# A change to a kernel

A Trainium2 kernel in raw Bass. Each change is traced through the code before it is run; then its result is given, and at the end why.

## The inputs

From the reference program:

~~~python
D_MODEL = 1024
BATCH = 1
SEQ = 512
DEPTH = 2
CHUNK = 64
N_META = 16
N_MIXERS = 2
D_FF = 4 * D_MODEL
EPS = 1e-6
M_HEADS = 8
M_DQK = D_MODEL // (2 * M_HEADS)
M_DV = D_MODEL // M_HEADS
M_QK = M_HEADS * M_DQK
M_V = M_HEADS * M_DV
M_IN = 2 * M_QK + 2 * M_V + 2 * M_HEADS
M_CHUNK = 64
A_HEADS = 8
A_DH = D_MODEL // (2 * A_HEADS)
A_DV = 2 * A_DH
Q_BLOCK = 128
SUBLN_EPS = 1e-5
N_MLSTM = (DEPTH + 1) // 2
N_DIFF = DEPTH // 2
kernel_name = "hybrid_mlstm_diffattn_stream_encoder"
_drawn_inputs = setup_inputs
def setup_inputs(seed: int = 0) -> dict:
    key = jax.random.key(seed)
    ks = jax.random.split(key, 16)
    nrm = jax.random.normal
    f32 = jnp.float32
    x = nrm(ks[0], (BATCH, SEQ, D_MODEL), f32)
    meta_tokens = nrm(ks[1], (N_META, D_MODEL), f32)
    norm_gains = 1.0 + 0.02 * nrm(ks[2], (DEPTH, 2, D_MODEL), f32)
    mlstm_w_in = nrm(ks[3], (N_MLSTM, D_MODEL, M_IN), f32) * D_MODEL ** -0.5
    ig_bias = 0.1 * nrm(ks[4], (N_MLSTM, M_HEADS), f32)
    fg_bias = jnp.linspace(3.0, 6.0, M_HEADS, dtype=f32)[None, :] + 0.1 * nrm(ks[5], (N_MLSTM, M_HEADS), f32)
    mlstm_b_gate = jnp.concatenate([ig_bias, fg_bias], axis=-1)
    mlstm_head_gain = 1.0 + 0.02 * nrm(ks[6], (N_MLSTM, M_V), f32)
    mlstm_w_out = nrm(ks[7], (N_MLSTM, M_V, D_MODEL), f32) * M_V ** -0.5
    diff_w_in = nrm(ks[8], (N_DIFF, D_MODEL, 3 * D_MODEL), f32) * D_MODEL ** -0.5
    diff_lambda = 0.1 * nrm(ks[9], (N_DIFF, 4, A_DH), f32)
    diff_head_gain = 1.0 + 0.02 * nrm(ks[10], (N_DIFF, A_HEADS * A_DV), f32)
    diff_w_out = nrm(ks[11], (N_DIFF, A_HEADS * A_DV, D_MODEL), f32) * (A_HEADS * A_DV) ** -0.5
    mlp_w_up = nrm(ks[12], (DEPTH, D_MODEL, D_FF), f32) * D_MODEL ** -0.5
    mlp_w_down = nrm(ks[13], (DEPTH, D_FF, D_MODEL), f32) * D_FF ** -0.5
    final_gain = 1.0 + 0.02 * nrm(ks[14], (D_MODEL,), f32)
    return {"x": x, "meta_tokens": meta_tokens, "norm_gains": norm_gains,
            "mlstm_w_in": mlstm_w_in, "mlstm_b_gate": mlstm_b_gate,
            "mlstm_head_gain": mlstm_head_gain, "mlstm_w_out": mlstm_w_out,
            "diff_w_in": diff_w_in, "diff_lambda": diff_lambda,
            "diff_head_gain": diff_head_gain, "diff_w_out": diff_w_out,
            "mlp_w_up": mlp_w_up, "mlp_w_down": mlp_w_down, "final_gain": final_gain}
def setup_inputs(seed=0):
    import zlib
    import numpy as np
    out = dict(_drawn_inputs(seed))
    spreads = {}
    factors = {'mlstm_head_gain': 5.08, 'diff_lambda': 8.0, 'diff_head_gain': 7.245, 'final_gain': 2.853}
    for name, (base, spread) in spreads.items():
        noise = np.random.default_rng([zlib.crc32(name.encode()), seed]).standard_normal(out[name].shape)
        drawn = base * np.exp(spread * noise) if base else spread * noise
        out[name] = __import__('jax').numpy.asarray(drawn.astype(out[name].dtype))
    for name, factor in factors.items():
        out[name] = (out[name] * factor).astype(out[name].dtype)
    return out
~~~

## The kernel

This version passes the check below. Parts that the changes do not touch are left out, as marked.

~~~python
from contextlib import ExitStack
import math
import concourse.bass as bass
from concourse import mybir
ALU = mybir.AluOpType
ACT = mybir.ActivationFunctionType
AX = mybir.AxisListType
F32 = mybir.dt.float32
F32R = mybir.dt.float32r
BF16 = mybir.dt.bfloat16
ds = bass.ds
P = 128
# ... lines 13 to 15 left out
T = NMETA + X
HALF = T // 2
CB = D // P
FF = 4096
GROUPS = FF // D
HEADS = 8
# ... lines 22 to 56 left out
SLOT = {"A11": 0, "A12": 1, "S2": 2, "S3": 3, "S1": 4, "S4": 5, "A22": 6}
# ... lines 58 to 63 left out
ALL = [(0, HALF), (HALF, HALF)]
# ... lines 65 to 67 left out
QSPLIT = 256
PIECES = [(0, 0, 256, B_S0, 0), (1, 128, 256, B_S0, 256),
# ... lines 70 to 72 left out
DCOL = [sum(q[2] - q[1] for q in PIECES[:n]) for n in range(len(PIECES) + 1)]
DW = DCOL[-1]
D_FULL = DCOL[-2]
# ... lines 76 to 96 left out
def exists(h):
    return not isinstance(h, int) or 0 <= h < HEADS
def program(nc, a, out):
    with ExitStack() as ctx:
# ... lines 101 to 125 left out
        tbuf = new("tbuf", [P, T])
        abuf_at = cursor[0]
        abuf = new("abuf", [P, T])
        acc = new("acc", [P, T])
        rb = new("rb", [P, T])
        ident = new("ident", [P, P])
        ones_r = new("ones_r", [P, P], F32R)
        ones = ones_r[:, :].bitcast(F32)
# ... lines 134 to 137 left out
        bias_i = new("bias_i", [HEADS, 1])
        bias_f = new("bias_f", [64, 1])
# ... lines 140 to 150 left out
        qkf, vf0, nf = (place(n, [P, T], F32, w0, limit) for n in ("qkf", "vf0", "nf"))
        sqh, sql = (place(n, [P, T], F32R, w0, limit) for n in ("sqh", "sql"))
        dmat = place("dmat", [P, DW], F32, w0, limit)
# ... lines 154 to 158 left out
        ks, qhs, qls, vh, vl, of, mbc, nmbc = (
# ... lines 160 to 170 left out
        for half, at in ((0, r0), (1, w0)):
# ... lines 172 to 178 left out
        t1 = place("t1", [P, HALF], F32, w0, limit)
# ... lines 180 to 182 left out
        gx, gabs, gexp, gln, glf, gone = (place(n, [64, T], F32, w0, a_end)
                                          for n in ("gx", "gabs", "gexp", "gln", "glf", "gone"))
        gi, gb, gu, gm, gnm = (place(n, [HEADS, T], F32, w0, a_end) for n in ("gi", "gb", "gu", "gm", "gnm"))
# ... lines 186 to 221 left out
        ps = ctx.enter_context(nc.psum_tensor("ps", [P, 8, 512], F32))
        gate_rows = nc.dram_tensor("gate_rows", [2 * HEADS, T], F32).ap()
        def sem(name):
            return ctx.enter_context(nc.semaphore(name))
        def sems(names):
            return [sem(n) for n in names.split()]
        raw_in = [sem(f"raw_in{i}") for i in range(RAW)]
        mrow_in = [sem(f"mrow_in{i}") for i in range(2)]
        nrow_in = [sem(f"nrow_in{i}") for i in range(2)]
        small_in, gains_in, more_in, meta_come, lamv_in, m_sent, nm_sent, out_sent = sems("small_in gains_in more_in meta_come lamv_in m_sent nm_sent out_sent")
        ones_made, consts, ident_made, gain_t, gain_rd, gw_zero, gwh_done, gw_ready = sems(
            "ones_made consts ident_made gain_t gain_rd gw_zero gwh_done gw_ready")
        x_t, hx_rd, meta_t0, hm_rd, ym_made, ym_hi, ym_lo = sems("x_t hx_rd meta_t0 hm_rd ym_made ym_hi ym_lo")
        split_hi, split_lo, unit_done, evac = sems("split_hi split_lo unit_done evac")
        h_ready, yh_done, y_ready, sq_done, acc_done, sum_done, ln_done, rb_ready = sems(
            "h_ready yh_done y_ready sq_done acc_done sum_done ln_done rb_ready")
        sqa_done, ah_done, a_ready = sems("sqa_done ah_done a_ready")
# ... lines 239 to 245 stand in the diff
            "stack_hi stack_lo v_t dexp dready emn_done")
        s_done, p_ready, pv_done, den_done, num_rd, den_sq, x_rd, ssq_done, t_rd = sems(
            "s_done p_ready pv_done den_done num_rd den_sq x_rd ssq_done t_rd")
        dsum_first, dsum_done, dsh_done, dsl_done = sems("dsum_first dsum_done dsh_done dsl_done")
        lsig, w_done, hln_done, e_done, rs_rd, z_mul, zh_rd, z_ready = sems(
            "lsig w_done hln_done e_done rs_rd z_mul zh_rd z_ready")
# ... lines 252 to 254 left out
        qhi_done, qlo_done, khi_done, klo_done, v_t1, vt_rd1, meta_t, meta_rd = sems(
            "qhi_done qlo_done khi_done klo_done v_t1 vt_rd1 meta_t meta_rd")
        pv_done1, pv_sq1, pv_rd1, ssq_done1, hln_done1, rs_rd1, z_mul1, zh_rd1 = sems(
# ... lines 258 to 261 left out
        rden_rd, e1_rd, attn_rd, at_t, at_rd, atl_rd = sems("rden_rd e1_rd attn_rd at_t at_rd atl_rd")
        mask_base, mask_half, mask_made, qm_done, vtl_rd1, metal_rd, vm_rd1, vm_dup, meta_dup = sems(
            "mask_base mask_half mask_made qm_done vtl_rd1 metal_rd vm_rd1 vm_dup meta_dup")
        lam_dve, lam_act = sems("lam_dve lam_act")
        hg_done, fsum, fln, frs, fmul_act, fmul_dve = sems("hg_done fsum fln frs fmul_act fmul_dve")
# ... lines 267 to 271 left out
        def halves(t):
            return t.rearrange("p (s n) -> p s n", s=2)
# ... lines 274 to 305 left out
        def _(sp):
# ... lines 307 to 312 left out
            sp.dma_start(bias_i[:, :], bg[0:HEADS, :]).then_inc(small_in, 16)
            sp.dma_start(bias_f[FG_ROW:FG_ROW + HEADS, :], bg[HEADS:2 * HEADS, :]).then_inc(small_in, 16)
            load_x(1)
            def load(slot, src, split=None):
                if split is not None:
                    sp.wait_ge(split_lo, split)
                sp.dma_start(raw[:, slot, :, :], src).then_inc(raw_in[slot], 16)
            def load_unit(slot, src, split):
                sp.wait_ge(split_lo, split)
# ... lines 322 to 325 left out
            def head0(h, split):
                for j in range(3):
                    if split is not None:
                        sp.wait_ge(split_lo, split + j)
# ... lines 330 to 376 left out
        def _(pool):
            nc.gpsimd.memset(ones, 1.0).then_inc(ones_made, 1)
            pool.wait_ge(ones_made, 1)
            nc.gpsimd.affine_select(out=ident[:, :], in_=ones, compare_op=ALU.is_equal, fill=0.0, base=0,
                                    pattern=[[-1, P]], channel_multiplier=1).then_inc(ident_made, 1)
            nc.gpsimd.memset(gwh[:, :, :].bitcast(F32), 0.0).then_inc(gw_zero, 1)
            nc.gpsimd.memset(gwl[:, :, :].bitcast(F32), 0.0).then_inc(gw_zero, 1)
            nc.gpsimd.memset(eps_d[:, :], EPS).then_inc(consts, 1)
            nc.gpsimd.memset(eps_s[:, :], SUBLN_EPS).then_inc(consts, 1)
            nc.gpsimd.memset(head_mean[:, :].bitcast(F32), 1.0 / P).then_inc(consts, 1)
            pool.wait_ge(consts, 3)
# ... lines 388 to 405 stand in the diff
                pool.dma_start(nmbc[p][:, :], gate_rows[ds(n + HEADS, 1), :].broadcast_to([P, T])).then_inc(nrow_in[p], 16)
            def step0(hd, par, pair):
# ... lines 408 to 414 stand in the diff
                        blk = dmat[0:w, c0:c0 + w]
                        last = nc.gpsimd.affine_select(out=blk, in_=blk, compare_op=ALU.is_ge, fill=0.0, base=0,
                                                       pattern=[[1, w]], channel_multiplier=-1)
# ... lines 418 to 423 stand in the diff
            for hd in range(-2, HEADS):
                step0(hd, hd % 2, hd // 2)
            pool.wait_ge(z_ready, HEADS)
            pool.dma_start(lamv[:, :, :], a["diff_lambda"][0:1].broadcast_to([P, 4, DQK])).then_inc(lamv_in, 16)
            pool.wait_ge(m_done, DONE[PAIRS - 5, "A22"])
# ... lines 429 to 452 left out
            with pool.Fori(0, HEADS - 1) as i:
                pool.wait_ge(sq_hi1, i + 1)
                nc.gpsimd.tensor_tensor(sql1[:, :], abuf[:, NMETA:T], sqh1[:, :].bitcast(F32),
                                        ALU.subtract).then_inc(sq_lo1, 1)
        @block.scalar
        def _(act):
            def copy(o, i, scale=1.0):
                return nc.scalar.activation(o, i, ACT.Copy, scale=scale)
            def split(u, k, layer):
                if k % 2 == 0:
                    o = u - (U_OUT0, U_OUT1)[layer]
                    act.wait_ge(raw_in[k // 2], 32 * layer + 16 + 16 * (o == 6) if k == 2 else 16 * layer + 16)
                wait(act, unit_done, u - RING + 1)
                copy(wh[:, k, :, :], raw[:, k // 2, :, P * (k % 2):P * (k % 2) + P]).then_inc(split_hi, 1)
            def split_unit(u, j, layer, head):
                act.wait_ge(unit_in[j], head * 16 + (CAME[layer][j] + 1) * 16)
                if layer == 0 and j == 0:
                    act.wait_ge(half_in, head * 16 + 16)
                wait(act, unit_done, u - 2)
                copy(wh[:, j, :, :], raw[:, j // 2, :, P * (j % 2):P * (j % 2) + P]).then_inc(split_hi, 1)
            def norm_prep(n, b, spans):
                t0 = spans[0][0]
                copy(yh[:, b, t0:T], h[:, b, t0:T], gains[:, 8 * n + b:8 * n + b + 1]).then_inc(yh_done, 1)
                act.wait_ge(acc_done, 8 * n + b)
                nc.scalar.activation(abuf[:, t0:T], h[:, b, t0:T], ACT.Square).then_inc(sq_done, 1)
            def norm_factor(n, spans, bank=B_SUM):
                act.wait_ge(sum_done, n + 1)
                src = ps[:, bank:bank + 2, 0:HALF] if len(spans) == 2 else ps[:, bank, 0:X]
                nc.scalar.activation(tokens(rb[:, :], spans), src, ACT.Ln, bias=eps_d[:, 0:1], scale=1.0 / D).then_inc(ln_done, 1)
                act.wait_ge(ln_done, n + 1)
                nc.scalar.activation(tokens(rb[:, :], spans), tokens(rb[:, :], spans), ACT.Exp, scale=-0.5).then_inc(rb_ready, 1)
# ... lines 484 to 493 left out
            for c in range(CB):
# ... lines 495 to 498 left out
                    copy(yh[:, :, 0:NMETA], ym[:, :, :]).then_inc(ym_hi, 1)
                wait(act, acc_done, c - 1)
                nc.scalar.activation((tbuf if c % 2 else abuf)[:, :], h[:, c, :], ACT.Square).then_inc(sq_done, 1)
                if c in (0, 2):
                    split_unit(c // 2, c // 2, 0, 0)
# ... lines 504 to 521 stand in the diff
                act.wait_ge(nrow_in[1 - par], pair * 16 + 16 * (par + 1))
                nc.scalar.activation(nmbc[1 - par][:, :], nmbc[1 - par][:, :], ACT.Exp, scale=2.0).then_inc(emn_done, 1)
            def step0(hd, par, pair):
                n1, nxt = hd + 1, exists(hd + 1)
                first = isinstance(hd, int) and hd < 0
                if exists(hd):
                    wait(act, pv_done, hd)
                    for n, (c0, c1) in enumerate(P_CUTS):
                        act.wait_ge(p_done, hd * len(P_CUTS) + (n + 1))
                        rows = 16 if c0 == D_FULL else P
                        copy(phi[0:rows, c0:c1], dmat[0:rows, c0:c1]).then_inc(ph_done, 1)
                if nxt and not first:
                    split_unit(n1 * 3 + 2, 2, 0, n1)
# ... lines 535 to 537 left out
                if exists(hd):
                    act.wait_ge(evac, hd * 3 + 3)
                    wait(act, w_done, hd)
                    nc.scalar.activation(tbuf[:, :], of[par][:, :], ACT.Abs).then_inc(lsig, 1)
                    act.wait_ge(lsig, hd * 3 + 1)
                    nc.scalar.activation(tbuf[:, :], tbuf[:, :], ACT.Exp, scale=-1.0).then_inc(lsig, 1)
                    act.wait_ge(lsig, hd * 3 + 2)
                    nc.scalar.activation(tbuf[:, :], tbuf[:, :], ACT.Ln, bias=1.0).then_inc(lsig, 1)
                if nxt:
                    act.wait_ge(evac, n1 * 3 + 1)
                    wait(act, s_done, hd)
                    copy(ks[1 - par][0:64, :], qkf[64:128, :])
# ... lines 550 to 555 stand in the diff
                        copy(gains[:, 32:56], ps[:, B_SUM, 64:88]).then_inc(ucol_rd, 1)
                if exists(hd):
                    act.wait_ge(pv_done, hd + 1)
                    wait(act, z_ready, hd)
                    wait(act, ssq_done, hd)
                    for b, t0, t1 in ((B_ND, 0, QSPLIT), (B_ND + 1, QSPLIT, T)):
                        copy(nf[:, t0:t1], ps[:, b, 0:t1 - t0], gains[:, ds(hd + 32, 1)])
                        last = nc.scalar.activation(abuf[:, t0:t1], ps[:, b, 0:t1 - t0], ACT.Square)
# ... lines 564 to 566 left out
                if nxt and not first:
                    decays(n1, par, pair)
                if exists(hd):
                    act.wait_ge(den_done, hd + 1)
                    nc.scalar.activation(acc[:, 0:QSPLIT], ps[:, B_ND, 0:QSPLIT], ACT.Square)
                    nc.scalar.activation(acc[:, QSPLIT:T], ps[:, B_ND + 1, 0:T - QSPLIT], ACT.Square).then_inc(den_sq, 1)
# ... lines 573 to 583 stand in the diff
                    if not nxt:
                        split(U_OUT0 + 3, 3, 0)
                    act.wait_ge(e_done, hd + 1)
                    nc.scalar.activation(acc[:, :], acc[:, :], ACT.Exp).then_inc(rs_rd, 1)
                if nxt:
                    act.wait_ge(v_t, n1 + 1)
                    wait(act, pv_done, hd)
# ... lines 591 to 599 stand in the diff
                    copy(ah[:, ds(hd, 1), :].rearrange("p o t -> p (o t)"), nf[:, :]).then_inc(zh_rd, 1)
            heads_loop(act, 1, step0, tail=0)
            def plain_hi(layer, i, m):
                act.wait_ge(m_raw[i % 2], 16 * (PAIRS // 2 * layer + i // 2 + 1))
                if i >= 2:
                    act.wait_ge(m_done, layer * N_DONE + last_plain_use(i, m))
# ... lines 606 to 608 left out
            def out_product(layer, base, n, spans):
                for k in range(8):
                    if k < 4:
                        split(base + k + 4, k, layer)
                    elif k < 6:
# ... lines 614 to 618 left out
            def mlp(layer, spans):
# ... lines 620 to 622 left out
                def form_hi(i, group):
                    act.wait_ge(s_made, 4 * (ranks + RANK[i] - 1) + (3 if group == "S23" else 4))
                    act.wait_ge(m_done, items + last_use(i, "S3" if group == "S23" else "S4"))
                    rows = slice(8, 16) if group == "S23" else slice(16, 24)
                    copy(hi[1 - i % 2][:, rows, :], lof[1 - i % 2][:, rows, :]).then_inc(m_hi, 1)
# ... lines 628 to 634 left out
                def snap(i):
                    act.wait_ge(m_done, items + DONE[i, "A11"])
                    wait(act, c_done, 7 * (ranks + RANK[i] - 1) - 7 + SUMS["U2"])
                    copy(t1[:, 0:w], ps[:, bank_of(i, "A11"), 0:w]).then_inc(t1_done, 1)
# ... lines 639 to 652 left out
                def last_down(i, m):
# ... lines 654 to 657 left out
                    else:
                        wait(act, acc_done, 32 + k)
                        nc.scalar.activation(abuf[:, NMETA:T], h[:, k, NMETA:T], ACT.Square).then_inc(sq_done, 1)
# ... lines 661 to 717 left out
            nc.scalar.activation(lam[:, 2:4], lam[:, 0:2], ACT.Exp).then_inc(lam_act, 1)
# ... lines 719 to 747 left out
            def step1(hd, par, pair):
# ... lines 749 to 776 left out
                if exists(hd - 1):
# ... lines 778 to 781 left out
                    wait(act, z_ready, hd + (HEADS - 1))
# ... lines 783 to 785 left out
                if exists(n1):
                    act.wait_ge(evac, n1 * 3 + (U_IN1 + 1))
# ... lines 788 to 804 left out
                if exists(n1):
                    act.wait_ge(evac, n1 * 3 + (U_IN1 + 2))
# ... lines 807 to 813 left out
                if exists(hd - 1):
                    act.wait_ge(ssq_done1, hd)
                    nc.scalar.activation(acc[:, NMETA:T], ps[:, B_PV1, :], ACT.Ln, bias=eps_s[:, 0:1]).then_inc(hln_done1, 1)
                    act.wait_ge(hln_done1, hd)
                    nc.scalar.activation(acc[:, NMETA:T], acc[:, NMETA:T], ACT.Exp, scale=-0.5).then_inc(rs_rd1, 1)
# ... lines 819 to 826 left out
            nc.scalar.activation(lam[:, 0:4], ps[:, 0, 0:4], ACT.Ln, bias=eps_d[:, 0:1], scale=1.0 / D).then_inc(fln, 1)
            act.wait_ge(fln, 1)
            nc.scalar.activation(lam[:, 0:4], lam[:, 0:4], ACT.Exp, scale=-0.5).then_inc(frs, 1)
# ... lines 830 to 834 left out
        def _(dve):
            V = nc.vector
            def split(u, k):
                dve.wait_ge(split_hi, u + 1)
                V.tensor_tensor(wl[:, k, :, :], raw[:, k // 2, :, P * (k % 2):P * (k % 2) + P],
                                wh[:, k, :, :].bitcast(F32), ALU.subtract).then_inc(split_lo, 1)
            def norm_prep(n, b, spans):
                t0 = spans[0][0]
                dve.wait_ge(yh_done, 8 * n + b + 1)
                V.scalar_tensor_tensor(yl[:, b, t0:T], h[:, b, t0:T], gains[:, 8 * n + b:8 * n + b + 1],
                                       yh[:, b, t0:T].bitcast(F32), ALU.mult, ALU.subtract).then_inc(y_ready, 1)
                dve.wait_ge(sq_done, 8 * n + b + 1)
                if b == 0:
                    V.tensor_copy(acc[:, t0:T], abuf[:, t0:T]).then_inc(acc_done, 1)
                else:
                    dve.wait_ge(acc_done, 8 * n + b)
                    V.tensor_tensor(acc[:, t0:T], acc[:, t0:T], abuf[:, t0:T], ALU.add).then_inc(acc_done, 1)
            def scaled(u, k, spans, dest, src=None):
                dve.wait_ge(unit_done, u + 1)
                V.tensor_tensor(tokens(dest, spans), src or banks(k, spans), tokens(rb[:, :], spans), ALU.mult).then_inc(evac, 1)
# ... lines 855 to 862 left out
            V.tensor_tensor(ym[:, :, :], h[:, :, 0:NMETA],
                            gains[:, 0:CB].rearrange("p (c o) -> p c o", o=1).broadcast_to([P, CB, NMETA]),
                            ALU.mult).then_inc(ym_made, 1)
# ... lines 866 to 869 left out
            V.tensor_copy(gwh[:, :, FG_ROW:FG_ROW + HEADS], graw[:, :, HEADS:2 * HEADS]).then_inc(gwh_done, 1)
            dve.wait_ge(gwh_done, 1)
            V.tensor_tensor(gwl[:, :, 0:HEADS], graw[:, :, 0:HEADS], gwh[:, :, 0:HEADS].bitcast(F32), ALU.subtract)
            V.tensor_tensor(gwl[:, :, FG_ROW:FG_ROW + HEADS], graw[:, :, HEADS:2 * HEADS],
                            gwh[:, :, FG_ROW:FG_ROW + HEADS].bitcast(F32), ALU.subtract).then_inc(gw_ready, 1)
            dve.wait_ge(ym_hi, 1)
            V.tensor_tensor(yl[:, :, 0:NMETA], ym[:, :, :], yh[:, :, 0:NMETA].bitcast(F32), ALU.subtract).then_inc(ym_lo, 1)
            def low(c):
                dve.wait_ge(yh_done, c + 1)
                V.scalar_tensor_tensor(yl[:, c, NMETA:T], ps[:, 4 + c % 2, :], gains[:, c:c + 1], yh[:, c, NMETA:T].bitcast(F32),
                                       ALU.mult, ALU.subtract).then_inc(y_ready, 1)
            for c in range(0, CB, 2):
                low(c)
                low(c + 1)
                if c in (0, 4):
                    split(c // 4, c // 4)
# ... lines 886 to 913 stand in the diff
            def column_sums(hd):
                d = dsum
                at = lambda n: dmat[:, DCOL[n]:DCOL[n + 1]]
                wait(dve, den_done, hd)
                V.tensor_tensor(d[:, 128:256], dmat[:, 128:256], at(1), ALU.add)
                V.tensor_copy(d[:, 0:128], dmat[:, 0:128])
                V.tensor_tensor(d[:, 256:528], at(2), at(4), ALU.add).then_inc(dsum_first, 1)
                dve.wait_ge(dsum_first, hd * 3 + 1)
                V.tensor_tensor(d[:, 256:528], d[:, 256:528], at(5), ALU.add).then_inc(dsum_first, 1)
                dve.wait_ge(dsum_first, hd * 3 + 2)
                V.tensor_tensor(d[:, 384:528], d[:, 384:528], at(3), ALU.add).then_inc(dsum_first, 1)
                dve.wait_ge(dsum_first, hd * 3 + 3)
                V.tensor_tensor(d[0:16, 512:528], d[0:16, 512:528], dmat[0:16, D_FULL:DW], ALU.add).then_inc(dsum_done, 1)
            def step0(hd, par, pair):
                n1, nxt = hd + 1, exists(hd + 1)
                first = isinstance(hd, int) and hd < 0
                if exists(hd):
# ... lines 931 to 938 left out
                    V.scalar_tensor_tensor(dm[0:16, D_FULL:DW], ps[0:16, B_S0 + 3, 272:288], SCORE_SCALE,
                                           dm[0:16, D_FULL:DW], ALU.mult, ALU.mult).then_inc(p_done, 1)
                    wait(dve, pv_done, hd)
                    for n, (c0, c1) in enumerate(P_CUTS):
                        rows = 16 if c0 == D_FULL else P
                        dve.wait_ge(ph_done, hd * len(P_CUTS) + (n + 1))
                        last = V.tensor_tensor(plo[0:rows, c0:c1], dm[0:rows, c0:c1],
                                               phi[0:rows, c0:c1].bitcast(F32), ALU.subtract)
                    last.then_inc(p_ready, 1)
                    column_sums(hd)
                    if nxt:
                        scaled(n1 * 3, 0, ALL, qkf[:, :])
                        split(n1 * 3 + 2, 2)
                    dve.wait_ge(dsh_done, hd + 1)
# ... lines 953 to 968 stand in the diff
                if nxt and not first:
                    wait(dve, v_t, n1)
                    scaled(n1 * 3 + 1, 1, ALL, vf0[:, :])
                if exists(hd):
# ... lines 973 to 981 stand in the diff
                    dve.wait_ge(x_rd, hd + 1)
                    V.scalar_tensor_tensor(acc[:, 0:QSPLIT], acc[:, 0:QSPLIT], EPS, ps[:, B_ND, 0:QSPLIT],
                                           ALU.mult, ALU.add)
                    V.scalar_tensor_tensor(acc[:, QSPLIT:T], acc[:, QSPLIT:T], EPS, ps[:, B_ND + 1, 0:T - QSPLIT],
                                           ALU.mult, ALU.add).then_inc(t_rd, 1)
                if nxt and not first:
                    split(n1 * 3 + 4, 1)
                if exists(hd):
                    dve.wait_ge(hln_done, hd + 1)
                    dve.wait_ge(w_done, hd + 1)
                    V.scalar_tensor_tensor(acc[:, :], acc[:, :], -0.5, of[par][:, :], ALU.mult, ALU.add).then_inc(e_done, 1)
                    if not nxt:
                        split(U_OUT0 + 3, 3)
# ... lines 995 to 1001 stand in the diff
                    V.tensor_tensor(nf[:, :], nf[:, :], acc[:, :], ALU.mult).then_inc(z_mul, 1)
                if nxt:
                    dve.wait_ge(vh_done, n1 + 1)
                    V.tensor_tensor(vl[1 - par][:, 0:4, :], ps[:, B_ND, :].rearrange("p (s e) -> p s e", e=P),
                                    vh[1 - par][:, 0:4, :].bitcast(F32), ALU.subtract)
                    V.tensor_tensor(vl[1 - par][0:16, 4, :], ps[0:16, B_ND + 1, 0:P],
                                    vh[1 - par][0:16, 4, :].bitcast(F32), ALU.subtract).then_inc(vl_done, 1)
                if exists(hd):
                    dve.wait_ge(zh_rd, hd + 1)
                    V.tensor_tensor(blk(al, hd), nf[:, :], blk(ah, hd).bitcast(F32), ALU.subtract).then_inc(z_ready, 1)
            heads_loop(dve, 1, step0, tail=0)
            def residual(u, k, b, spans, ready=None, src=None):
                dve.wait_ge(unit_done, u + 1)
                ins = V.tensor_tensor(tokens(h[:, b, :], spans), src or banks(k, spans), tokens(h[:, b, :], spans), ALU.add)
                ins.then_inc(evac, 1)
                if ready is not None:
                    dve.wait_ge(evac, u + 1)
                    V.nop().then_inc(h_ready, 1)
            def plain_lo(layer, i, m):
                dve.wait_ge(m_hi, layer * N_READY + READY[i, m])
                V.tensor_tensor(lo[1 - i % 2][:, slots(i, m), :], raw[:, i % 2, :, P * m:P * m + P],
                                hi[1 - i % 2][:, slots(i, m), :].bitcast(F32), ALU.subtract).then_inc(m_lo, 1)
# ... lines 1024 to 1031 left out
            def mlp(layer, spans):
# ... lines 1033 to 1050 left out
                def form_lo(i, group):
                    dve.wait_ge(s_made, 4 * (ranks + RANK[i]))
                    dve.wait_ge(m_hi, layer * N_READY + READY[i, group])
                    rows = slice(8, 16) if group == "S23" else slice(16, 24)
                    V.tensor_tensor(lo[1 - i % 2][:, rows, :], lof[1 - i % 2][:, rows, :],
                                    hi[1 - i % 2][:, rows, :].bitcast(F32), ALU.subtract).then_inc(m_lo, 1)
                def natural_lo(i, both):
                    dve.wait_ge(m_hi, layer * N_READY + READY[i, "A1" if both else "A22"])
                    rows, src = (slice(0, 8), raw[:, i % 2, :, 0:P]) if both else (slice(24, 28), raw[:, i % 2, 4:8, P:2 * P])
                    V.tensor_tensor(lo[1 - i % 2][:, rows, :], src, hi[1 - i % 2][:, rows, :].bitcast(F32),
                                    ALU.subtract).then_inc(m_lo, 1)
                def block_of(i, m):
                    return 8 * (4 * layer + i // 8) + 2 * (i % 8) + m
                def total(i, name):
                    base = 7 * (ranks + RANK[i] - 1)
                    p = lambda product: ps[:, bank_of(i, product), 0:w]
                    first, second = slice(t0, mid), slice(mid, T)
# ... lines 1068 to 1095 left out
                    V.tensor_tensor(o, x, y, ALU.add).then_inc(c_done, 1)
                def act_lo(i, m):
                    b, k = block_of(i, m), 2 * (i % 8) + m
                    dve.wait_ge(ah_done, b + 1)
                    V.tensor_tensor(al[:, k, t0:T], ab[m][:, t0:T], ah[:, k, t0:T].bitcast(F32), ALU.subtract).then_inc(a_ready, 1)
                def evacuate(i, m):
                    dve.wait_ge(m_done, items + DONE[i, m])
                    src = plain_out(layer, i, m)
                    if is_up(i):
# ... lines 1105 to 1107 left out
                        V.scalar_tensor_tensor(tokens(tb[m][:, :], spans), src, 0.0, tokens(rb[:, :], spans),
                                               ALU.max, ALU.mult).then_inc(m_evac, 1)
                        return
                    k = 2 * (i % 8) + m - 8
                    V.tensor_tensor(tokens(h[:, k, :], spans), src, tokens(h[:, k, :], spans), ALU.add).then_inc(m_evac, 1)
                    if i >= PAIRS - 4:
# ... lines 1114 to 1117 left out
                        else:
                            dve.wait_ge(sq_done, 32 + k + 1)
                            if k == 0:
                                V.tensor_copy(acc[:, NMETA:T], abuf[:, NMETA:T]).then_inc(acc_done, 1)
                            else:
                                dve.wait_ge(acc_done, 32 + k)
                                V.tensor_tensor(acc[:, NMETA:T], acc[:, NMETA:T], abuf[:, NMETA:T], ALU.add).then_inc(acc_done, 1)
                def scaled_y(b0):
                    dve.wait_ge(unit_done, (U_OUT0, U_OUT1)[layer] + 8)
                    dve.wait_ge(evac, (U_OUT0, U_OUT1)[layer] + 8)
                    dve.wait_ge(rb_ready, norm + 1)
                    for b in range(b0, b0 + 4):
                        V.scalar_tensor_tensor(yn[b // 2][:, b % 2, t0:T], h[:, b, t0:T], gain(b), rb[:, t0:T],
                                               ALU.mult, ALU.mult).then_inc(yn_done, 1)
# ... lines 1132 to 1278 left out
            def step1(hd, par, pair):
# ... lines 1280 to 1326 left out
                if isinstance(hd, int) and hd == HEADS:
                    dve.wait_ge(sq_hi1, HEADS)
                    V.tensor_tensor(sql1[:, :], abuf[:, NMETA:T], sqh1[:, :].bitcast(F32), ALU.subtract).then_inc(sq_lo1, 1)
                if exists(hd - 1):
                    dve.wait_ge(rs_rd1, hd)
                    V.tensor_tensor(zf[:, :], zf[:, :], acc[:, NMETA:T], ALU.mult).then_inc(z_mul1, 1)
# ... lines 1333 to 1347 left out
            for i in range(4):
                dve.wait_ge(out_t[1], i + 1)
                V.tensor_scalar(fin[:, i, X:D], ps[:, OUT_BANKS[i][1], :], lam[:, i:i + 1], None, ALU.mult).then_inc(fmul_dve, 1)
        @block.tensor
        def _(pe):
            mm = nc.tensor.matmul
            def blocks(u, slot, mh, ml, spans, bank, free, kb0=0, kb1=CB, block_wait=None):
                if kb0 == 0:
                    pe.wait_ge(split_lo, u + 1)
                    wait(pe, evac, free)
                for kb in range(kb0, kb1):
                    if block_wait is not None:
                        block_wait(kb)
# ... lines 1361 to 1371 left out
            def mean_squares(n, spans, bank=B_SUM):
                pe.wait_ge(acc_done, 8 * n + 8)
# ... lines 1374 to 1376 left out
            def y_block(n):
                return lambda kb: pe.wait_ge(y_ready, 8 * n + kb + 1)
            def z_block(layer):
                return lambda kb: pe.wait_ge(z_ready, HEADS * layer + kb + 1)
            def part0(n1, j, kb0, kb1):
                first = isinstance(n1, int) and n1 == 0
                if first and j == 2:
                    pe.wait_ge(ln_done, 1)
                bank = 2 * j if first else B_S0 if j == 1 else 0
                blocks(n1 * 3 + j, j, yh, yl, ALL, bank, 0 if first else n1 * 3 + min(j, 1), kb0, kb1)
            def out_part0(k, kb0, kb1):
                if kb0 == 0 and k > 0:
                    pe.wait_ge(p_ready, HEADS)
                blocks(U_OUT0 + k, k, ah, al, ALL, 2 * k, U_OUT0, kb0, kb1, z_block(0))
            def weighted(par, passes, done):
                seen = set()
                for n, (j, t0, t1, _, _) in enumerate(PIECES):
                    rows = TILES0[j][1]
                    b, c = (B_ND, t0) if t1 <= QSPLIT else (B_ND + 1, t0 - QSPLIT)
                    for i, (what, lo) in enumerate(passes):
# ... lines 1397 to 1399 left out
                        seen.add(b)
                last.then_inc(done, 1)
            def step0(hd, par, pair):
                n1, nxt = hd + 1, exists(hd + 1)
                first = isinstance(hd, int) and hd < 0
                if exists(hd):
                    pe.wait_ge(stack_lo, hd + 1)
                    wait(pe, p_ready, hd)
                    if isinstance(hd, int) and hd == 0:
                        pe.wait_ge(evac, 3)
                        pe.wait_ge(consts, 6)
                    for j, t0, t1, b, c in PIECES:
                        s0, rows = TILES0[j]
                        for m, q in enumerate((qhs[par], qls[par])):
# ... lines 1414 to 1419 stand in the diff
                    out_part0(0, 0, 6)
                if exists(hd):
                    pe.wait_ge(p_ready, hd + 1)
                    pe.wait_ge(vl_done, hd + 1)
                    v_hi, v_lo = lambda rows, j: vh[par][0:rows, j, :], lambda rows, j: vl[par][0:rows, j, :]
                    weighted(par, ((v_hi, False), (v_hi, True), (v_lo, False)), pv_done)
                if nxt and not first:
                    part0(n1, 1, 0, CB)
                elif not nxt:
                    out_part0(1, 0, 4)
                if exists(hd):
                    pe.wait_ge(num_rd, hd + 1)
                    pe.wait_ge(dsl_done, hd + 1)
                    for b, t0, t1 in ((B_ND, 0, QSPLIT), (B_ND + 1, QSPLIT, T)):
                        for m, d in enumerate((dsh, dsl)):
                            last = mm(ps[:, b, 0:t1 - t0], ones_r[:, :], d[:, t0:t1], start=(m == 0), stop=(m == 1))
                    last.then_inc(den_done, 1)
                if nxt:
                    part0(n1, 2, 0, 4)
                else:
                    out_part0(1, 4, 7)
                if exists(hd):
                    pe.wait_ge(den_sq, hd + 1)
                    pe.wait_ge(sq_lo, hd + 1)
                    for b, t0, t1 in ((B_ND, 0, QSPLIT), (B_ND + 1, QSPLIT, T)):
# ... lines 1445 to 1460 stand in the diff
                    wait(pe, t_rd, n1)
                    for s, (t0, w) in enumerate(TILES0):
                        o = ps[:, B_ND, P * s:P * (s + 1)] if w == P else ps[0:w, B_ND + 1, 0:P]
                        last = nc.tensor.transpose(o, vf0[:, t0:t0 + w], ident[:, :])
                    last.then_inc(v_t, 1)
            def turn_x(c):
# ... lines 1467 to 1484 left out
            for kb in range(CB):
                pe.wait_ge(y_ready, kb + 1)
                if kb + 2 < CB:
                    turn_x(kb + 2)
                if kb == 0:
                    pe.wait_ge(ym_lo, 1)
                for n, (w, m) in enumerate(((gwh, yh), (gwh, yl), (gwl, yh))):
                    for s, (t0, w_) in enumerate(ALL):
                        last = mm(ps[0:40, 6 + s, 0:w_], w[:, kb, :], m[:, kb, t0:t0 + w_],
                                  start=(kb == 0 and n == 0), stop=(kb == CB - 1 and n == 2))
# ... lines 1495 to 1506 stand in the diff
            for k in range(3):
                out_part0(k, 7, CB)
            pe.wait_ge(t_rd, HEADS)
            for k in range(3, 8):
                blocks(U_OUT0 + k, k % 4, ah, al, ALL, 2 * (k % 4), U_OUT0 + k - 3)
# ... lines 1512 to 1518 left out
            def mlp(layer, spans):
# ... lines 1520 to 1524 left out
                def plain(i, m, first, end):
                    if first == 0:
                        plain_waits(i, m)
                    b, half = plain_bank(layer, i, m), 1 - i % 2
                    mh, ml = (yh, yl) if is_up(i) else (ah, al)
                    for kb in range(first, end):
                        if (i, m) == (0, 0):
                            pe.wait_ge(y_ready, 8 * norm + kb + 1)
                        if not is_up(i) and i % 8 == 4 and m == 0:
                            pe.wait_ge(a_ready, 8 * (4 * layer + i // 8) + kb + 1)
# ... lines 1535 to 1540 left out
                def plain_waits(i, m):
                    pe.wait_ge(m_lo, ready + READY[i, m])
                    c = PLAINS[i, m] - 1
                    if i < 2:
                        pe.wait_ge(evac, u_out + 5 + 2 * i + m)
# ... lines 1546 to 1553 left out
                def product(i, name):
# ... lines 1555 to 1574 left out
                    row = 4 * SLOT[name]
# ... lines 1576 to 1602 left out
            def part(n1, j, kb0, kb1, block_wait=None):
                free = n1 * 3 + (U_IN1 + (-2, 0, 2)[j])
                first = isinstance(n1, int) and n1 == 0
# ... lines 1606 to 1610 left out
                blocks(n1 * 3 + (U_IN1 + j), j, yh, yl, SEQ if j == 0 else ALL, bank, free, kb0, kb1, block_wait)
# ... lines 1612 to 1658 left out
            def step1(hd, par, pair):
                n1, nxt = hd + 1, exists(hd + 1)
# ... lines 1661 to 1790 left out
~~~

## The check

Each version is built for the chip and then run in the instruction-level simulator with its race detector on. The run must end, and the outputs must be finite and agree with the reference within bounds. A version can fail by a data race, a semaphore race, a deadlock, NaN or inf, wrong values, a read of memory that it has not written, or a refusal by the build. The simulator fills memory that was never written with NaN and refuses most reads of bytes that still belong to an earlier tile. The race detector takes semaphore waits and drains, with what follows from them, as order. Queue order serves between TensorE's matmuls and transposes, except in the row-tile case below; on another engine it does not order a compute instruction's write after an earlier compute instruction's read, whatever the distance. It also counts as data races, when nothing orders them, two engines on one PSUM bank and 32-partition quadrant, reads included; two matmuls from different row tiles of one tiling mode into one bank and quadrant; and two Pool instructions in which different Q7 cores both read or both write the same 16 partitions, the cores being counted from each operand's start partition. A wait on an engine's compute instruction covers its earlier compute instructions. Most reads of SBUF or PSUM bytes last written under another tensor's name are refused, padding included.

## Change 1, to the kernel above

~~~diff
--- before.py
+++ after.py
@@ -239,7 +239,7 @@
         m_raw = [sem(f"m_raw{i}") for i in range(RAW)]
         m_hi, m_lo, s_made, m_done, c_done, m_relu, m_evac = sems("m_hi m_lo s_made m_done c_done m_relu m_evac")
         yn_done, t_made, th_done, tl_done, y2_hi, y2_lo, t1_done = sems("yn_done t_made th_done tl_done y2_hi y2_lo t1_done")
-        gate_mm, gate_dve, gate_act, u_t, ucol_rd = sems("gate_mm gate_dve gate_act u_t ucol_rd")
+        gate_mm, gate_dve, gate_act, u_t, ucol_rd, m_spread = sems("gate_mm gate_dve gate_act u_t ucol_rd m_spread")
         sq_hi, sq_lo, sq_hi1, sq_lo1 = sems("sq_hi sq_lo sq_hi1 sq_lo1")
         p_done, ph_done, vh_done, vl_done = sems("p_done ph_done vh_done vl_done")
         stack_hi, stack_lo, v_t, dexp, dready, emn_done = sems(
@@ -388,18 +388,15 @@
             for par in range(2):
                 nc.gpsimd.memset(qls[par][64:128, :].bitcast(F32), 0.0).then_inc(consts, 1)
             pool.wait_ge(consts, 5)
-            for c in range(1, CB):
+            for c in range(1, CB - 1):
                 pool.wait_ge(sq_done, c + 1)
                 wait(pool, acc_done, c if c > 1 else 0)
                 nc.gpsimd.tensor_tensor(acc[:, :], abuf[:, :] if c == 1 else acc[:, :], (abuf, tbuf)[c % 2][:, :],
                                         ALU.add).then_inc(acc_done, 2 if c == 1 else 1)
             nc.gpsimd.memset(gone[:, :], 1.0).then_inc(consts, 1)
             pool.wait_ge(consts, 6)
-            pool.wait_ge(gate_dve, 8)
+            pool.wait_ge(gate_dve, 7)
             pool.dma_start(gate_rows[0:HEADS, :], gm[:, :]).then_inc(m_sent, 16)
-            pool.wait_ge(gate_dve, 10)
-            pool.dma_start(gate_rows[HEADS:2 * HEADS, :], gnm[:, :]).then_inc(nm_sent, 16)
-            pool.wait_ge(m_sent, 16)
             def m_row(n, p):
                 pool.dma_start(mbc[p][:, :], gate_rows[ds(n, 1), :].broadcast_to([P, T])).then_inc(mrow_in[p], 16)
             def nm_row(n, p):
@@ -408,7 +405,8 @@
                 n1, n2 = hd + 1, hd + 2
                 if exists(n2):
                     wait(pool, dexp, n1)
-                    m_row(n2, par)
+                    if not (isinstance(hd, int) and n2 == 0):
+                        m_row(n2, par)
                 if exists(n1):
                     pool.wait_ge(dexp, n1 + 1)
                     for c0, w in DIAG:
@@ -418,6 +416,9 @@
                     last.then_inc(dready, 1)
                 if exists(n2):
                     if isinstance(hd, int) and n2 == 0:
+                        pool.wait_ge(gate_dve, 9)
+                        pool.dma_start(gate_rows[HEADS:2 * HEADS, :], gnm[:, :]).then_inc(nm_sent, 16)
+                        pool.wait_ge(m_sent, 16)
                         pool.wait_ge(nm_sent, 16)
                     wait(pool, x_rd, n1)
                     nm_row(n2, par)
@@ -504,18 +505,24 @@
             split_unit(2, 2, 0, 0)
             norm_factor(0, ALL, 4)
             fg = slice(FG_ROW, FG_ROW + HEADS)
-            act.wait_ge(gate_dve, 2)
-            nc.scalar.activation(gabs[fg, :], gx[fg, :], ACT.Abs).then_inc(gate_act, 1)
+            act.wait_ge(gate_dve, 1)
+            nc.scalar.activation(gabs[fg, :], gx[fg, :], ACT.Abs, bias=bias_f[fg, 0:1]).then_inc(gate_act, 1)
             act.wait_ge(gate_act, 1)
             nc.scalar.activation(gexp[fg, :], gabs[fg, :], ACT.Exp, scale=-1.0).then_inc(gate_act, 1)
             act.wait_ge(gate_act, 2)
             nc.scalar.activation(gln[fg, :], gexp[fg, :], ACT.Ln, bias=1.0).then_inc(gate_act, 1)
             def decays(n1, par, pair):
                 wait(act, dsum_done, n1)
-                act.wait_ge(mrow_in[1 - par], pair * 16 + 16 * (par + 1))
+                first = isinstance(n1, int) and n1 == 0
+                if first:
+                    act.wait_ge(m_spread, 1)
+                else:
+                    act.wait_ge(mrow_in[1 - par], pair * 16 + 16)
                 for n, (j, t0, t1, _, _) in enumerate(PIECES):
                     rows = TILES0[j][1]
-                    last = nc.scalar.activation(dmat[0:rows, DCOL[n]:DCOL[n + 1]], mbc[1 - par][0:rows, t0:t1], ACT.Exp,
+                    half = int(t0 >= QSPLIT)
+                    m = ps[0:rows, half, t0 - QSPLIT * half:t1 - QSPLIT * half] if first else mbc[1 - par][0:rows, t0:t1]
+                    last = nc.scalar.activation(dmat[0:rows, DCOL[n]:DCOL[n + 1]], m, ACT.Exp,
                                                 bias=ucol[0:rows, j, ds(n1, 1)], scale=-1.0)
                 last.then_inc(dexp, 1)
             def row(par, pair):
@@ -550,6 +557,8 @@
                     copy(qhs[1 - par][0:64, :], qkf[0:64, :])
                     copy(qhs[1 - par][64:128, :], qkf[0:64, :]).then_inc(stack_hi, 1)
                     if first:
+                        split_unit(3, 0, 0, 1)
+                        split_unit(4, 1, 0, 1)
                         act.wait_ge(u_t, 1)
                         copy(ucol[:, 0:4, :], ps[:, B_SUM, 0:32].rearrange("p (s g) -> p s g", s=4))
                         copy(ucol[0:16, 4, :], ps[0:16, B_SUM, 32:40])
@@ -573,11 +582,13 @@
                     if not nxt:
                         act.wait_ge(unit_done, U_OUT0)
                         split(U_OUT0 + 2, 2, 0)
-                if nxt:
+                if nxt and not first:
                     split_unit(n1 * 3 + 3, 0, 0, n1 + 1)
-                    if not first:
-                        split_unit(n1 * 3 + 4, 1, 0, n1 + 1)
-                        row(par, pair)
+                    split_unit(n1 * 3 + 4, 1, 0, n1 + 1)
+                    row(par, pair)
+                if first:
+                    act.wait_ge(ucol_rd, 1)
+                    decays(0, 1, -1)
                 if exists(hd):
                     act.wait_ge(t_rd, hd + 1)
                     nc.scalar.activation(acc[:, :], acc[:, :], ACT.Ln).then_inc(hln_done, 1)
@@ -591,9 +602,6 @@
                     copy(vh[1 - par][:, 0:4, :], ps[:, B_ND, :].rearrange("p (s e) -> p s e", e=P))
                     copy(vh[1 - par][0:16, 4, :], ps[0:16, B_ND + 1, 0:P]).then_inc(vh_done, 1)
                 if first:
-                    split_unit(4, 1, 0, 1)
-                    act.wait_ge(ucol_rd, 1)
-                    decays(0, 1, -1)
                     row(1, -1)
                 if exists(hd):
                     act.wait_ge(z_mul, hd + 1)
@@ -886,28 +894,39 @@
                 if c + 2 < CB:
                     x_out(c + 2)
                     x_out(c + 3)
+            dve.wait_ge(sq_done, CB)
+            dve.wait_ge(acc_done, CB - 1)
+            V.tensor_tensor(acc[:, :], acc[:, :], tbuf[:, :], ALU.add).then_inc(acc_done, 1)
             ig, fg = slice(0, HEADS), slice(FG_ROW, FG_ROW + HEADS)
             split(2, 2)
             dve.wait_ge(rb_ready, 1)
             dve.wait_ge(gate_mm, 1)
             V.tensor_tensor(halves(gx[fg, :]), ps[fg, 6:8, 0:HALF], halves(rb[fg, :]), ALU.mult).then_inc(gate_dve, 1)
-            dve.wait_ge(gate_dve, 1)
+            V.tensor_tensor(halves(gi[:, :]), ps[ig, 6:8, 0:HALF], halves(rb[ig, :]), ALU.mult).then_inc(gate_dve, 1)
+            dve.wait_ge(gate_act, 1)
             V.tensor_scalar(gx[fg, :], gx[fg, :], bias_f[fg, 0:1], None, ALU.add).then_inc(gate_dve, 1)
-            V.tensor_tensor(halves(gi[:, :]), ps[ig, 6:8, 0:HALF], halves(rb[ig, :]), ALU.mult).then_inc(gate_dve, 1)
+            scaled(0, 0, ALL, qkf[:, :])
             dve.wait_ge(gate_dve, 3)
-            V.tensor_scalar(gi[:, :], gi[:, :], bias_i[:, 0:1], None, ALU.add).then_inc(gate_dve, 1)
             dve.wait_ge(gate_act, 3)
             V.scalar_tensor_tensor(glf[ig, :], gx[fg, :], 0.0, gln[fg, :], ALU.min, ALU.subtract).then_inc(gate_dve, 1)
-            dve.wait_ge(gate_dve, 5)
+            dve.wait_ge(gate_dve, 4)
             dve.wait_ge(consts, 6)
             V.tensor_tensor_scan(gb[:, :], gone[ig, :], glf[ig, :], 0.0, ALU.mult, ALU.add).then_inc(gate_dve, 1)
+            dve.wait_ge(gate_dve, 5)
+            V.scalar_tensor_tensor(gu[:, :], gi[:, :], bias_i[:, 0:1], gb[:, :], ALU.add, ALU.subtract).then_inc(gate_dve, 1)
             dve.wait_ge(gate_dve, 6)
-            V.tensor_tensor(gu[:, :], gi[:, :], gb[:, :], ALU.subtract).then_inc(gate_dve, 1)
+            V.tensor_tensor_scan(gm[:, :], gu[:, :], gu[:, :], 0.0, ALU.max, ALU.max).then_inc(gate_dve, 1)
+            def stacks_lo(n1, par):
+                dve.wait_ge(stack_hi, n1 + 1)
+                q, k = qkf[0:64, :], qkf[64:128, :]
+                V.tensor_tensor(ks[1 - par][64:128, :], k, ks[1 - par][0:64, :].bitcast(F32), ALU.subtract)
+                V.tensor_tensor(qls[1 - par][0:64, :], q, qhs[1 - par][0:64, :].bitcast(F32),
+                                ALU.subtract).then_inc(stack_lo, 1)
+            stacks_lo(0, 1)
+            scaled(1, 1, ALL, vf0[:, :])
             dve.wait_ge(gate_dve, 7)
-            V.tensor_tensor_scan(gm[:, :], gu[:, :], gu[:, :], 0.0, ALU.max, ALU.max).then_inc(gate_dve, 1)
+            V.tensor_tensor(gnm[:, :], gb[:, :], gm[:, :], ALU.add).then_inc(gate_dve, 1)
             dve.wait_ge(gate_dve, 8)
-            V.tensor_tensor(gnm[:, :], gb[:, :], gm[:, :], ALU.add).then_inc(gate_dve, 1)
-            dve.wait_ge(gate_dve, 9)
             V.tensor_scalar(gnm[:, :], gnm[:, :], -1.0, NM_MAX, ALU.mult, ALU.min).then_inc(gate_dve, 1)
             def blk(t, j):
                 return t[:, ds(j, 1), :].rearrange("p o t -> p (o t)")
@@ -953,16 +972,11 @@
                     V.tensor_tensor(dsl[:, :], dsum[:, :], dsh[:, :].bitcast(F32), ALU.subtract).then_inc(dsl_done, 1)
                     dve.wait_ge(lsig, hd * 3 + 3)
                     V.scalar_tensor_tensor(of[par][:, :], of[par][:, :], 0.0, tbuf[:, :], ALU.min, ALU.subtract).then_inc(w_done, 1)
-                if nxt:
-                    if first:
-                        scaled(0, 0, ALL, qkf[:, :])
-                        scaled(1, 1, ALL, vf0[:, :])
-                        scaled(2, 0, ALL, of[0][:, :], ps[:, 4:6, 0:HALF])
-                    dve.wait_ge(stack_hi, n1 + 1)
-                    q, k = qkf[0:64, :], qkf[64:128, :]
-                    V.tensor_tensor(ks[1 - par][64:128, :], k, ks[1 - par][0:64, :].bitcast(F32), ALU.subtract)
-                    V.tensor_tensor(qls[1 - par][0:64, :], q, qhs[1 - par][0:64, :].bitcast(F32),
-                                    ALU.subtract).then_inc(stack_lo, 1)
+                if first:
+                    split(3, 0)
+                    scaled(2, 0, ALL, of[0][:, :], ps[:, 4:6, 0:HALF])
+                elif nxt:
+                    stacks_lo(n1, par)
                 if exists(hd):
                     dve.wait_ge(sq_hi, hd + 1)
                     V.tensor_tensor(sql[:, :], abuf[:, :], sqh[:, :].bitcast(F32), ALU.subtract).then_inc(sq_lo, 1)
@@ -973,9 +987,9 @@
                     dve.wait_ge(den_sq, hd + 1)
                     dve.wait_ge(emn_done, hd + 1)
                     V.tensor_tensor(acc[:, :], acc[:, :], nmbc[par][:, :], ALU.max).then_inc(x_rd, 1)
-                if nxt:
+                if nxt and not first:
                     split(n1 * 3 + 3, 0)
-                elif exists(hd):
+                elif exists(hd) and not nxt:
                     split(U_OUT0 + 2, 2)
                 if exists(hd):
                     dve.wait_ge(ssq_done, hd + 1)
@@ -995,7 +1009,6 @@
                 if nxt and not first:
                     scaled(n1 * 3 + 2, 0, ALL, of[1 - par][:, :])
                 if first:
-                    dve.wait_ge(ucol_rd, 1)
                     split(4, 1)
                 if exists(hd):
                     dve.wait_ge(rs_rd, hd + 1)
@@ -1414,6 +1427,8 @@
                             last = mm(ps[0:rows, b, c:c + t1 - t0], ks[par][:, s0:s0 + rows], q[:, t0:t1],
                                       start=(m == 0), stop=(m == 1))
                     last.then_inc(s_done, 1)
+                if isinstance(hd, int) and hd == 0:
+                    pe.wait_ge(dexp, 1)
                 if nxt and not first:
                     part0(n1, 0, 0, CB)
                 elif not nxt:
@@ -1445,16 +1460,22 @@
                         for m, sq in enumerate((sqh, sql)):
                             last = mm(ps[:, b, 0:t1 - t0], head_mean[:, :], sq[:, t0:t1], start=(m == 0), stop=(m == 1))
                     last.then_inc(ssq_done, 1)
-                if nxt:
+                if nxt and not first:
                     part0(n1, 2, 4, CB)
                 if first:
-                    pe.wait_ge(gate_dve, 7)
+                    pe.wait_ge(gate_dve, 6)
                     pe.wait_ge(rb_ready, 1)
                     for s, (t0, w) in enumerate(TILES0):
                         last = nc.tensor.transpose(ps[0:w, B_SUM, 8 * s:8 * s + 8], gu[:, t0:t0 + w],
                                                    ident[0:HEADS, 0:HEADS])
                     pe.wait_ge(more_in, 3 * 16)
                     nc.tensor.transpose(ps[:, B_SUM, 64:88], more_rows[:, :], ident[0:24, 0:24]).then_inc(u_t, 1)
+                    pe.wait_ge(gate_dve, 7)
+                    pe.wait_ge(evac, 1)
+                    for s, (t0, t1) in enumerate(((0, QSPLIT), (QSPLIT, T))):
+                        last = mm(ps[:, s, 0:t1 - t0], ones[0:1, :], gm[0:1, t0:t1], start=True, stop=True)
+                    last.then_inc(m_spread, 1)
+                    part0(n1, 2, 4, CB)
                     pe.wait_ge(ucol_rd, 1)
                 if nxt:
                     pe.wait_ge(evac, n1 * 3 + 2)
@@ -1495,12 +1516,12 @@
                 if kb == CB - 1:
                     last.then_inc(gate_mm, 1)
                     mean_squares(0, ALL, 4)
-                if kb >= 1:
+                if 1 <= kb < 6:
                     part0(0, 0, kb - 1, kb)
-                if kb >= 4:
+                if 4 <= kb < 6:
                     part0(0, 1, kb - 4, kb - 3)
-            part0(0, 0, 7, CB)
-            part0(0, 1, 4, CB)
+            part0(0, 0, 5, CB)
+            part0(0, 1, 2, CB)
             heads_loop(pe, 1, step0, tail=0)
             out_part0(0, 6, 7)
             out_part0(2, 0, 7)
~~~

### Trace

1. Hunks in order.
 - A new semaphore, `m_spread`.
 - Pool: the square-sum loop stops at c = 6. `gm` is sent at `gate_dve` 7, and the `gnm` send plus the `m_sent` wait move into step -2. `m_row(0)` is dropped, so `mrow_in[0]` loses one increment.
 - ACT: `Abs` takes `bias_f`; `decays` reads PSUM banks 0 and 1 for head 0, with new `mrow_in` counts. `split_unit(3..)`, `split_unit(4..)` and the first `decays` move earlier.
 - DVE: the last square add; gates renumbered 10 to 9; `scaled(0)`, `scaled(1)` and `stacks_lo(0, 1)` moved among the gates; a `ucol_rd` wait removed.
 - PE: a `dexp` wait at head 0, a K = 1 matmul into banks 0 and 1, unit 2's second half placed after it, and the unit 0/1 split changed.

2. Square sums. Pool runs c = 1..6: `acc_done` goes 2, 3, 4, 5, 6, 7. DVE waits `sq_done` 8 and `acc_done` 7, then adds `tbuf`. Block 7 is odd, so its square is in `tbuf`. ACT overwrote `tbuf` there after `acc_done` 6, which is the c = 5 add, the last earlier reader. DVE makes it 8, and `mean_squares` waits `8 * n + 8` = 8. Could DVE be held by PE? The add follows `low(7)`; PE's turns come earlier in its loop than `mean_squares`. Closed.

3. Gate numbering: `gx` 1, `gi` 2, `gx` plus bias 3, `glf` 4, `gb` 5, `gu` 6, `gm` 7, `gnm` 8 and 9. Readers: `glf` waits 3 and `gate_act` 3, the scan waits 4, `gu` waits 5 (covers `gi`), `gm` 6, `gnm` 7 then 8, PE transposes 6, Pool 7 and 9. All match their producers.

4. Does DVE overwrite `gx` while ACT reads it? ACT waits `gate_dve` 1 and raises `gate_act` on the `Abs`; DVE waits `gate_act` 1 before the in-place add. That orders both the read-after-write and the write-after-read. `Abs(gx + bias)` equals the former value, as the Trainium skill gives ACTIVATE as func(scale·in + bias). `bias_f[fg]` lies on the same partitions as `gx[fg]`. Its load is waited for in no printed ACT line; DVE used it formerly, and hunk 886-913 holds no `small_in` wait, so DVE's wait lies before `gate_dve` 1 and ACT inherits it. `gu = (gi + bias_i) - gb` is the same arithmetic, with one pointer scalar.

5. Units. PE: kb = 1..5 gives unit 0 blocks 0..4, then 5..7; kb = 4, 5 gives unit 1 blocks 0, 1, then 2..7. Complete and in order. `scaled(0)` needs `unit_done` 1 and `scaled(1)` needs 2; neither PE part waits on a gate. `evac` goes 1, 2, then 3 with `of[0]`, as PE's waits expect.

6. `stacks_lo(0, 1)` waits `stack_hi` 1. ACT reaches that copy after `gate_act` 3 and `evac` 1, and DVE gave `evac` 1 before `glf`. No cycle. The two subtractions are unchanged, still a pair starting in different quadrants followed by one whose first input starts elsewhere; by the skill's held rule the second waits for the first.

7. Splits. ACT order stays 0, 1, 2, 3, 4. `split_unit(3, 0, 0, 1)` waits `unit_done` 1, which frees `wh` slot 0; `split_unit(4, 1, 0, 1)` waits 2. DVE `split(3, 0)` waits `split_hi` 4 and `split(4, 1)` waits 5, so `wl` inherits the release. Loads depend on `split_lo`, at 3 after the early `split(2, 2)`. For hd ≥ 0 the conditions select the former branches; at hd = 7 only `U_OUT0 + 2` runs.

8. Spread matmul. `ones[0:1, :]` with `gm[0:1, t0:t1]`: both fp32, one partition, widths 256 and 272, one bank each, `start=True`. PE waits `gate_dve` 7 for `gm` and `evac` 1 for DVE's read of banks 0 and 1. `ones` was written before `ident`, behind Pool's `ones_made` wait, and PE has used `ident` for the x turns. It sums one product, so each partition gets head 0's row.

9. Could `B_SUM` be bank 0 or 1, so that ACT's `ucol` copy collides? The earlier transposes there waited no `evac`, while DVE evacuated banks 0..5, so only 6 or 7 fits a race-free starting version. Unit 2's accumulation in 4 and 5 is therefore untouched by the transposes and by the spread put between its halves. The gates' bank 6/7 reads ended at `gate_dve` 2.

10. `decays` at head 0: waits `ucol_rd` 1 and `m_spread` 1. `half` picks bank 1 for t0 ≥ 256, and offsets subtract 256, as `weighted` does with `QSPLIT`. PE raises `m_spread` before it waits `ucol_rd`, and ACT raises `ucol_rd` before waiting `m_spread`: no cycle. Who writes banks 0 and 1 next? `part0(1, 0)` in step 0, behind `pe.wait_ge(dexp, 1)`. The guard `hd == 0` matches the existing `evac` 3 guard; the loop helper's body is left out.

11. Row counts. `mrow_in[1]`: rows 1, 3, … give 16, 32; hd = 0 waits 16 and hd = 2 waits 32. `mrow_in[0]`: rows 2, 4, … give 16, 32; hd = 1 (pair 0) waits 16 and hd = 3 waits 32; hd = 5 waits 48 for row 6. All match. `m_row(1)` comes in Pool's step -1, after step -2 waited `m_sent`, so DRAM order holds. `row(1, -1)` waits `nrow_in[0]` 16, raised by `nm_row(0, 0)` in step -2, which needs `gate_dve` 9; DVE gets there through `stack_hi` and `unit_done` 2 alone.

12. The removed DVE `ucol_rd` wait: `split(4, 1)` touches `raw`, `wh` and `wl`, none written by the `ucol` copies. Later DVE work on bank 6/7 waits `vh_done`, which follows `ucol_rd` on ACT.

13. Shared bytes. `qkf`, `vf0` and `dmat` are now written while some gate tiles live: `qkf` before `glf` reads `gx`, `vf0` and perhaps `dmat` before `gnm` reads `gb`. All are placed with base `w0`, but the gates have limit `a_end`; the cursor lines 180-182 are left out. Successive `place` calls from `w0` plainly do not reset the cursor, so `w0` reads as that cursor. Overlap is not shown by any printed line; a residual risk remains.

14. Weighing: counts, bank handovers and waits close. The riskiest new access is ACT's read of banks 0 and 1 against PE's next unit, closed by `pe.wait_ge(dexp, 1)`; the unseen gate layout is the main doubt. The forecast is a pass.

Verdict before the run: it passes the check (chance of passing: 75 in 100).

### Result

The version passed the check. It also gave the right result on a Trainium2 chip.

## Why change 1 passed

A near version failed with a data race:

~~~text
PsumBankConflict: PSUM bank conflict (core 0): Activation READ(ps) and the earlier DVE READ(ps) both use PSUM bank 2, partitions 0-31, and nothing orders them: the earlier instruction is DVE instruction #38 and engine Activation is only synchronized with DVE instructions through #35.
Prior Instruction I-2669 : DVE TensorTensor wait:S[unit_done]>=2 out=[dt.float32@vf0_78_set:[[528, 128], [1, 528]]] in=[dt.float32@ps_set+1024:[[4096, 128], [512, 2], [1, 264]], dt.float32@rb_60_set:[[528, 128], [1, 528]]] op=AluOpType.mult  update:S[evac]++1
[cut]
~~~

From that version to this one:

~~~diff
--- before.py
+++ after.py
@@ -521,5 +521,5 @@
                 for n, (j, t0, t1, _, _) in enumerate(PIECES):
                     rows = TILES0[j][1]
-                    half = t0 // QSPLIT
+                    half = int(t0 >= QSPLIT)
                     m = ps[0:rows, half, t0 - QSPLIT * half:t1 - QSPLIT * half] if first else mbc[1 - par][0:rows, t0:t1]
                     last = nc.scalar.activation(dmat[0:rows, DCOL[n]:DCOL[n + 1]], m, ACT.Exp,
@@ -1428,4 +1428,6 @@
                                       start=(m == 0), stop=(m == 1))
                     last.then_inc(s_done, 1)
+                if isinstance(hd, int) and hd == 0:
+                    pe.wait_ge(dexp, 1)
                 if nxt and not first:
                     part0(n1, 0, 0, CB)
~~~

The place most easily broken is the last piece of head 0's decays. `m_spread` puts `gm` in two banks: tokens 0 to 255 in bank 0 and the other 272 in bank 1. ACT must therefore address a piece at t0 = 512 as bank 1, columns 256 to 272. `half = int(t0 >= QSPLIT)` gives 1 there.

The near version's `half = t0 // QSPLIT` gives 0 and 1 for every t0 below 512, but 2 at 512, with offset 0. ACT then read bank 2 with nothing to order that read after DVE's own read of the bank for `scaled(1, 1, ALL, vf0[:, :])`. The message names exactly that DVE TensorTensor, on `ps_set+1024`, which is bank 2 at 512 columns a bank, against an ACT read of bank 2. The low partitions, 0-31, fit `rows` for the 16-row last tile. Of the two places that differ, only `half` changes an ACT read, and only at t0 = 512, so that piece is the one. The other, `pe.wait_ge(dexp, 1)`, holds only PE, whose next unit writes from bank 0, and does not order ACT after DVE. Unraced, the index would still have fetched unit 1's product instead of `gm` (not run).

The deciding rule is the check's: two engines on one PSUM bank and quadrant, reads included; the Trainium skill's PSUM page says the chip raises a collision error there too. In this version DVE's reads of banks 0 and 1 end at `evac` 1, which PE awaits before the spread, and ACT waits `m_spread`.

The trace in hindsight. The forecast was right. Step 10 decided it: `half` sends every t0 from 256 up to bank 1. It never worked t0 = 512 by hand, the one value at which the division differs.

Step 11 is false in "through `stack_hi` and `unit_done` 2 alone": DVE's path to `gate_dve` 9 also passes `sq_done` 8, `acc_done` 7, `rb_ready` 1, `gate_mm` 1, `gate_act` 3 and `consts` 6. Its finding of no cycle stands.

Steps 4 (the `bias_f` load), 9 (`B_SUM` in bank 6 or 7), 12 (the bank behind `vh_done`) and 13 (`place`) rested on left-out lines. The pass settles in the simulator step 13's doubt, that the moved `qkf` and `vf0` writes might spoil live gate tiles, and step 4's load order.

To carry over. When a read moves from a flat row to a row split unevenly over two PSUM banks, compute bank and offset for the last piece: a floor division by the split point names a third bank once the second part is longer than the first.
